# A change to a kernel

A Trainium2 kernel in Tile for eight cores. Each change is traced through the code before it is run; then its result is given, and at the end why.

## The inputs

From the reference program:

~~~python
D_MODEL = 1024
BATCH = 1
SEQ = 512
DEPTH = 2
GRID_W = 64
CTX_LEN = 256
N_MIXERS = 2
N_HEADS = 16
QK_NOPE_DIM = 64
QK_ROPE_DIM = 32
V_HEAD_DIM = 64
Q_LORA_RANK = 512
KV_LORA_RANK = 256
ROPE_THETA = 10000.0
Q_BLOCK = 128
CONV_WIDTH = 31
N_EXPERTS = 64
TOP_K = 6
N_GROUPS = 8
TOPK_GROUPS = 4
EXPERT_DIM = 256
SHARED_DIM = 256
ROUTED_SCALE = 2.5
EXPERT_BLOCK = 128
NORM_EPS = 1e-6
kernel_name = "hybrid_mla_conformer_moe_dit"
_drawn_inputs = setup_float32
def setup_float32(seed: int = 0) -> dict:
    key = jax.random.key(0)
    ks = iter(jax.random.split(key, 40))
    f32 = jnp.float32
    D = D_MODEL
    n_mla = (DEPTH + N_MIXERS - 1) // N_MIXERS
    n_conv = DEPTH // N_MIXERS
    def nrm(shape, scale):
        return jax.random.normal(next(ks), shape, f32) * scale
    def gain(shape):
        return 1.0 + nrm(shape, 0.1)
    return {
        "x": nrm((BATCH, SEQ, D), 1.0),
        "c": nrm((BATCH, D), 1.0),
        "ctx": nrm((BATCH, CTX_LEN, D), 1.0),
        "c_ctx": nrm((D,), 1.0),
        "mod_w": nrm((DEPTH, D, 6 * D), 0.5 * D ** -0.5),
        "mod_b": nrm((DEPTH, 6 * D), 0.02),
        "norm_mix_w": gain((DEPTH, D)),
        "norm_ffn_w": gain((DEPTH, D)),
        "mla_wq_a": nrm((n_mla, D, Q_LORA_RANK), D ** -0.5),
        "mla_q_norm": gain((n_mla, Q_LORA_RANK)),
        "mla_wq_b": nrm((n_mla, Q_LORA_RANK, N_HEADS * (QK_NOPE_DIM + QK_ROPE_DIM)), Q_LORA_RANK ** -0.5),
        "mla_wkv_a": nrm((n_mla, D, KV_LORA_RANK + QK_ROPE_DIM), D ** -0.5),
        "mla_kv_norm": gain((n_mla, KV_LORA_RANK)),
        "mla_wkv_b": nrm((n_mla, KV_LORA_RANK, N_HEADS * (QK_NOPE_DIM + V_HEAD_DIM)), KV_LORA_RANK ** -0.5),
        "mla_wo": nrm((n_mla, N_HEADS * V_HEAD_DIM, D), (N_HEADS * V_HEAD_DIM) ** -0.5),
        "conv_pw1_w": nrm((n_conv, D, 2 * D), D ** -0.5),
        "conv_pw1_b": nrm((n_conv, 2 * D), 0.02),
        "conv_dw_w": nrm((n_conv, CONV_WIDTH, D), CONV_WIDTH ** -0.5),
        "conv_dw_b": nrm((n_conv, D), 0.02),
        "conv_norm_w": gain((n_conv, D)),
        "conv_norm_b": nrm((n_conv, D), 0.02),
        "conv_pw2_w": nrm((n_conv, D, D), D ** -0.5),
        "conv_pw2_b": nrm((n_conv, D), 0.02),
        "router_w": nrm((DEPTH, D, N_EXPERTS), D ** -0.5),
        "router_bias": nrm((DEPTH, N_EXPERTS), 0.01),
        "exp_w1": nrm((DEPTH, N_EXPERTS, D, EXPERT_DIM), D ** -0.5),
        "exp_w3": nrm((DEPTH, N_EXPERTS, D, EXPERT_DIM), D ** -0.5),
        "exp_w2": nrm((DEPTH, N_EXPERTS, EXPERT_DIM, D), EXPERT_DIM ** -0.5),
        "shared_w1": nrm((DEPTH, D, SHARED_DIM), D ** -0.5),
        "shared_w3": nrm((DEPTH, D, SHARED_DIM), D ** -0.5),
        "shared_w2": nrm((DEPTH, SHARED_DIM, D), SHARED_DIM ** -0.5),
        "final_norm_w": gain((D,)),
    }
def setup_float32(seed=0):
    import zlib
    import numpy as np
    out = dict(_drawn_inputs(seed))
    spreads = {}
    factors = {'conv_pw1_b': 4.622, 'conv_dw_b': 3.816, 'conv_norm_b': 4.478, 'conv_pw2_b': 3.299}
    for name, (base, spread) in spreads.items():
        noise = np.random.default_rng([zlib.crc32(name.encode()), seed]).standard_normal(out[name].shape)
        drawn = base * np.exp(spread * noise) if base else spread * noise
        out[name] = __import__('jax').numpy.asarray(drawn.astype(out[name].dtype))
    for name, factor in factors.items():
        out[name] = (out[name] * factor).astype(out[name].dtype)
    return out
def setup_inputs():
    return {k: jnp.asarray(v).astype(jnp.bfloat16) for k, v in setup_float32(0).items()}
~~~

## The kernel

This version passes the check below. Parts that the changes do not touch are left out, as marked.

~~~python
import numpy as np
import ml_dtypes
from concourse import mybir
import concourse.bass as bass
ALL8 = ("core_a", "core_b", "hbm")
BF = mybir.dt.bfloat16
F32 = mybir.dt.float32
I32 = mybir.dt.int32
ACT = mybir.ActivationFunctionType
OP = mybir.AluOpType
AX = mybir.AxisListType
RG = [list(range(8))]
EPS = 1e-6
PT = 22
NB = 5
W = 128 * NB
def input_shard_spec():
    return {
        "x": (None, ALL8, None),
        "ctx": (None, ALL8, None),
        "mod_w": (None, None, ALL8),
        "mod_b": (None, ALL8),
# ... lines 23 to 30 left out
def _consts():
    ident = np.eye(128, dtype=np.float32)
# ... lines 33 to 37 left out
    col = np.tile(np.arange(64, dtype=np.float32), 8)
# ... lines 39 to 50 left out
    iota = np.tile(np.arange(1, 129, dtype=np.float32), (128, 1))
    big = np.concatenate([ident, sel.reshape(128, 256), tri, iota, qtab, qtab2], axis=1)
    return big.astype(ml_dtypes.bfloat16)
def _ktab():
    row = np.repeat(np.arange(8, dtype=np.float32), 64)
    col = np.tile(np.arange(64, dtype=np.float32), 8)
    inv = (10000.0 ** (-np.arange(0, 16, 2, dtype=np.float32) / 16)).astype(np.float32)
    ar, ac = row[:, None] * inv, col[:, None] * inv
    ang = np.concatenate([ar, ar, ac, ac], axis=-1).astype(np.float32)
    sgn = np.where(np.arange(32) % 16 < 8, -1.0, 1.0).astype(np.float32)
    t = np.zeros((8, 96, 64), np.float32)
    t[:, 0:64, 0:32] = np.cos(ang).reshape(8, 64, 32)
    t[:, 0:64, 32:64] = (np.sin(ang) * sgn).reshape(8, 64, 32)
    t[:, 64:96, 0:32] = 1.0
    return t.reshape(768, 64)
def kernel(tc, ins, outs):
    nc = tc.nc
    from contextlib import ExitStack
    with ExitStack() as es:
        _body(tc, nc, ins, outs, es)
def _body(tc, nc, ins, outs, es):
    V, S, G, T, SP = nc.vector, nc.scalar, nc.gpsimd, nc.tensor, nc.sync
# ... lines 73 to 75 left out
    def phase(name):
        if stack:
            stack.pop().close()
        from contextlib import ExitStack
        e = ExitStack()
        cur[0] = e.enter_context(tc.sbuf_pool(name=name, bufs=1, reuse_waits="tile"))
        stack.append(e)
    wpool = es.enter_context(tc.sbuf_pool(name="wexp", bufs=6))
    pp = es.enter_context(tc.psum_pool(name="ps", bufs=4))
    def sb(shape, dt, name, tag=None, bufs=None, p=None):
        return (p or cur[0]).tile(list(shape), dt, name=name, tag=tag or name, bufs=bufs or 1)
    def big(name):
        return pp.tile([128, 1024], F32, name=name, tag="big", bufs=2)
    def mid(shape, dt, name):
        return pp.tile(list(shape), dt, name=name, tag="mid", bufs=4)
# ... lines 91 to 93 left out
    def after(dma, *ops):
        for op in ops:
            tc.add_manual_dep(dma.ins, op.ins.name,
                              mybir.DependencyInfo(mybir.DependencyClass.Sync, mybir.DependencyReason.DATA),
                              reason="load order")
        return dma
    def rows(ap1d):
        return ap1d.rearrange("(n c) -> n c", c=128)
    def rows2(ap2d):
        return ap2d.rearrange("l (n c) -> (l n) c", c=128)
# ... lines 104 to 123 left out
    def load_modw(l, *gate):
        src = ins["mod_w"][l].rearrange("(k p) n -> p k n", p=128)
        for k in range(0, 8, 4):
            after(SP.dma_start(out=modw[l][:, k:k + 4, :], in_=src[:, k:k + 4, :]), *gate)
    load_modw(0)
    ident = kc[:, 0:128]
    sel = kc[:, 128:384].rearrange("p (q m) -> p q m", q=4)
    tri = kc[:, 384:512]
    iota1 = kc[:, 512:640]
    kca = sb([128, 1024], BF, "kca")
    qtabs = (kca[:, 0:512], kca[:, 512:1024])
# ... lines 135 to 143 left out
    def load_att(*gate):
        wqsrc = ins["mla_wq_b"][0].rearrange("(k p) (h n) -> p k h n", p=128, h=2)
        b1 = ins["conv_pw1_b"][0].rearrange("(s n) -> s n", s=2)
        for o, i_ in ((wqa[:], ins["mla_wq_a"][0].rearrange("(k p) n -> p k n", p=128)),
                      (ktl[:], kten[bass.ds(pid * 96, 96), :]),
                      *((wkvb[:, :, s_, h, :], ins["mla_wkv_b"][0].rearrange("(k p) (h s n) -> p k h s n", p=128, h=2, s=2)[:, :, h, s_, :])
                        for s_ in range(2) for h in range(2)),
# ... lines 151 to 158 left out
                      (vecs_b[32:33, :], rows(ins["conv_dw_b"][0])),
                      (vecs_b[33:35, :], b1[:, bass.ds(pid * 128, 128)]),
                      (dww[:], ins["conv_dw_w"][0])):
            after(SP.dma_start(out=o, in_=i_), *gate)
# ... lines 163 to 170 left out
    def load_shared(l, *gate):
        w1, w3, w2 = shw[l]
        for o, i_ in ((w1[:], ins["shared_w1"][l].rearrange("(k p) n -> p k n", p=128)),
                      (w3[:], ins["shared_w3"][l].rearrange("(k p) n -> p k n", p=128)),
                      (w2[:], ins["shared_w2"][l].rearrange("(k p) n -> p k n", p=128))):
            after(SP.dma_start(out=o, in_=i_), *gate)
    def load_expert(l, e, *gate):
        w1 = wpool.tile([128, 8, 256], BF, name=f"ew1_{l}_{e}", tag="ew1")
        w3 = wpool.tile([128, 8, 256], BF, name=f"ew3_{l}_{e}", tag="ew3")
        w2 = wpool.tile([128, 2, 1024], BF, name=f"ew2_{l}_{e}", tag="ew2")
        for t, n in ((w1, "exp_w1"), (w3, "exp_w3"), (w2, "exp_w2")):
            after(SP.dma_start(out=t[:], in_=ins[n][l, e].rearrange("(k p) n -> p k n", p=128)), *gate)
        return w1, w3, w2
    identf = sb([128, 128], F32, "identf", p=perm)
    V.tensor_copy(identf[:], ident)
    negh = sb([128, 1], F32, "negh", p=perm)
    ones_f = sb([128, 1], F32, "ones_f", p=perm)
# ... lines 188 to 194 left out
    def rstd_of(ss, n, D, name):
        t = sb([n, 1], F32, name + "_t", tag="rs_t", bufs=2)
        V.tensor_scalar(t[:], ss, 1.0 / D, EPS, op0=OP.mult, op1=OP.add)
        r = sb([n, 1], F32, name + "_r", tag="rs_r", bufs=2)
        rstd_last[0] = G.tensor_tensor(r[:], t[:], negh[0:n, :], op=OP.pow)
        return r
    def rms_rstd(src, n, D, name):
        junk = sb([n, D], BF, name + "_j", tag="junk")
        ss = sb([n, 1], F32, name + "_s", tag="rs_s", bufs=2)
        S.activation(junk[:], src, ACT.Square, accum_out=ss[:])
        return rstd_of(ss[:], n, D, name)
    def resid(half_ps, g, xprev, name):
        xn = sb([64, 1024], F32, name, tag="xs", bufs=2, p=perm)
        ssq = sb([64, 2], F32, name + "_q", tag="ssq", bufs=2, p=perm)
        junk = sb([64, 1024], BF, name + "_k", tag="junk")
        for n in range(2):
            o, c_ = half_ps(n), slice(n * 512, n * 512 + 512)
            V.tensor_tensor(xn[:, c_], o, g[:, c_], op=OP.mult)
            V.tensor_tensor(xn[:, c_], xn[:, c_], xprev[:, c_], op=OP.add)
            S.activation(junk[:, c_], xn[:, c_], ACT.Square, scale=1.0 / 32.0, accum_out=ssq[:, n:n + 1])
        return xn, ssq
    def rstd_ms(ssq, name):
        t = sb([64, 1], F32, name + "_t", tag="rs_t", bufs=2)
        V.tensor_scalar(t[:], ssq[:, 0:1], ssq[:, 1:2], EPS, op0=OP.add, op1=OP.add)
        r = sb([64, 1], F32, name + "_r", tag="rs_r", bufs=2)
        G.tensor_tensor(r[:], t[:], negh[0:64, :], op=OP.pow)
        return r
    vT = sb([128, 85], F32, "vT", p=perm)
    vps = mid([128, 50], BF, "vps")
    T.transpose(vps[:], va_[:], ident[0:50, 0:50])
    V.tensor_copy(vT[:, 0:50], vps[:])
    th = sb([128, 16], F32, "th")
# ... lines 227 to 249 left out
            (r,) = cc.sems
            cc.remote_dma_broadcast_einops(every[:], mine[:].rearrange("p a b -> p (a b)"), remote_sem=r,
                                           repeat="R p f -> S p R f")
            cc.wait_inc(r, 16, acquire=[every[:]])
        got_mod.append(got)
        mods.append(every[:].rearrange("p r (j v) -> p (r j) v", v=nv))
    do_mod(0, 2)
    def mv(l, chunk, v=0):
        return mods[l][:, chunk * 8:(chunk + 1) * 8, v]
    def scale_of(l, chunk, wcol, name, v=0):
        t = sb([128, 8], F32, name, tag="sc", bufs=3, p=perm)
        V.scalar_tensor_tensor(t[:], mv(l, chunk, v), 1.0, vT[:, wcol:wcol + 8], op0=OP.add, op1=OP.mult)
        return t
    gates = {}
    def do_gate(l, i, *gate):
        gI = sb([128, 8, 128], BF, f"gI{l}{i}", tag="gI")
        after(G.tensor_tensor(gI[:], ident.unsqueeze(1).to_broadcast([128, 8, 128]),
                              mv(l, (2, 5)[i]).unsqueeze(2).to_broadcast([128, 8, 128]), op=OP.mult), *gate)
        g = sb([64, 1024], BF, f"gate{l}{i}", tag="gate", bufs=3, p=perm)
        for h in range(2):
            ps = mid([64, 512], F32, f"gps{l}{i}{h}")
            T.matmul(ps[:], ones64[:], gI[:, 4 * h:4 * h + 4, :], start=True, stop=True)
            S.activation(g[:, h * 512:(h + 1) * 512], ps[:], ACT.Copy)
        gates[l, i] = g
    def spin(out, rhs, n, *gate):
        m, w = out.shape[0], out.shape[1]
        for i in range(n):
            after(T.matmul(out, ident[:, 0:m], rhs[:, 0:w], start=True, stop=True), *(gate if i == 0 else ()))
    ones_b = sb([128, 128], BF, "ones_b", p=perm)
    G.memset(ones_b[:], 1.0)
    iota8 = sb([128, 8], F32, "iota8", p=perm)
# ... lines 281 to 287 left out
    hps = pp.tile([128, 8, 96], BF, name="hps", tag="big", bufs=2)
    for k in range(8):
        T.transpose(hps[:, k, :], xh[:, k * 128:(k + 1) * 128], ident[0:96, 0:96])
    s1x = scale_of(0, 1, 28, "s1x", 0)
    s1c = scale_of(0, 1, 28, "s1c", 1)
# ... lines 293 to 300 left out
    for half in (0, 1):
        o, i_ = 8 * half, 8 * (1 - half)
        S.activation(wkva[:, :, 288:320].rearrange("p k (b n) -> p k b n", b=2)[:, :, :, o:o + 8],
                     wkva[:, :, 256:288].rearrange("p k (b n) -> p k b n", b=2)[:, :, :, i_:i_ + 8], ACT.Copy)
    kvps = mid([96, 320], F32, "kvps")
    spin(kvps[:], modw[0][:, 0, :], 12, got_mod[0])
# ... lines 307 to 309 left out
    for k in range(8):
        after(T.matmul(qps[:], hT[:, k, 0:64], wqa[:, k, :], start=(k == 0), stop=(k == 7)), *([got_kv] if k == 0 else []))
    rkv = rms_rstd(kvps[:, 0:256], 96, 256, "nkv")
    rq = rms_rstd(qps[:], 64, 512, "nq")
# ... lines 314 to 327 left out
    for k in range(3):
        T.transpose(tps[:, k, :], ckv[:, k * 128:(k + 1) * 128], ident[0:96, 0:96])
    for k in range(2):
        V.tensor_scalar(lat[:, 256 + 96 * k:352 + 96 * k], tps[:, k, :], vT[:, 48 + k:49 + k], None, op0=OP.mult)
# ... lines 332 to 335 left out
    for k in range(4):
        T.transpose(tq[:, k, :], cq[:, k * 128:(k + 1) * 128], ident[0:64, 0:64])
    got_q = V.tensor_tensor(lat[:, 0:256].rearrange("p (k t) -> p k t", k=4), tq[:],
                    vT[:, 44:48].unsqueeze(2).to_broadcast([128, 4, 64]), op=OP.mult)
    latA = sb([128, 8, 544], BF, "latA")
    with tc.collective(replica_groups=RG, shared_outs=[latA[:]], sems=2) as cc:
        r1, r2 = cc.sems
        cc.remote_dma_broadcast_einops(latA[:, :, 256:544], lat[:, 256:544], remote_sem=r1, repeat="R p f -> S p R f")
        cc.remote_dma_broadcast_einops(latA[:, :, 0:256], lat[:, 0:256], remote_sem=r2, repeat="R p f -> S p R f")
        cc.wait_inc(r1, 16, acquire=[latA[:, :, 256:544]])
        cc.wait_inc(r2, 16, acquire=[latA[:, :, 0:256]])
    def ckvT(k):
        return latA[:, :, 256 + 96 * k:352 + 96 * k]
# ... lines 349 to 353 left out
        after(SP.dma_start(out=rwt[l][:], in_=ins["router_w"][l].rearrange("(k p) n -> p k n", p=128)), got_lat)
        after(SP.dma_start(out=rbias[l][:], in_=ins["router_bias"][l:l + 1, :].to_broadcast([64, 64])), got_lat)
    after(SP.dma_start(out=wo[:], in_=ins["mla_wo"][0].rearrange("(k p) n -> p k n", p=128)), got_lat)
# ... lines 357 to 364 left out
    kpv = kps[:].rearrange("p (a b) -> p a b", a=2)[:, :, 0:384]
    S.activation(kT[0][0:64, :].rearrange("p (a b) -> p a b", a=2), kpv[0:64], ACT.Copy)
    V.tensor_copy(kT[1][64:128, :].rearrange("p (a b) -> p a b", a=2), kpv[64:128])
    qT = []
# ... lines 369 to 379 left out
    for i in range(0, 6, 3):
        vp = mid([128, 3, 128], F32, f"vp{i}")
        for j in range(3):
            for k in range(2):
                T.matmul(vp[:, j, :], ckv_c[:, k, (i + j) * 128:(i + j + 1) * 128], wkvb[:, k, 1].rearrange("p h n -> p (h n)"),
                         start=(k == 0), stop=(k == 1))
        S.activation(vv[:, i:i + 3, :], vp[:], ACT.Copy)
    rwf = []
    for l in range(2):
# ... lines 389 to 391 left out
    O = sb([128, 4, 128], BF, "O")
    def scores(h, qi):
        sp = big(f"sp{h}{qi}")
        for half in range(2):
            T.matmul(sp[:, half * 512:half * 512 + 384], qT[h][:, qi * 128:(qi + 1) * 128],
                     kT[h][:, half * 384:(half + 1) * 384], start=True, stop=True)
        spv = sp[:].rearrange("p (a b) -> p a b", a=2)[:, :, 0:384]
        nm = sb([128, 1], F32, f"nm{h}{qi}", tag="nm", bufs=3)
        V.tensor_reduce(nm[:], spv, axis=AX.XY, op=OP.max, negate=True)
        P = sb([128, 768], BF, f"P{h}{qi}", tag="P", bufs=3)
        sm = sb([128, 1], F32, f"sm{h}{qi}", tag="sm", bufs=3)
        S.activation(P[:].rearrange("p (a b) -> p a b", a=2), spv, ACT.Exp, bias=nm[:], accum_out=sm[:])
        return P, sm
    def values(h, qi, P, sm):
        pt = mid([128, 6, 128], BF, f"pt{h}{qi}")
        for j in range(6):
            got_p = T.transpose(pt[:, j, :], P[:, j * 128:(j + 1) * 128], ident)
        pts = sb([128, 6, 128], BF, f"pts{h}{qi}", tag="pts", bufs=3)
        (S.copy if qi % 2 else V.tensor_copy)(pts[:], pt[:])
        ri = sb([128, 1], F32, f"ri{h}{qi}", tag="ri", bufs=3)
        V.reciprocal(ri[:], sm[:])
        op_ = mid([128, 512], F32, f"op{h}{qi}")
        spin(op_[:, 64:512], qT[0][:], 2, got_p)
        for j in range(6):
            T.matmul(op_[:, 0:64], pts[:, j, :], vv[:, j, h * 64:(h + 1) * 64], start=(j == 0), stop=(j == 5))
        V.tensor_scalar(O[:, qi, h * 64:(h + 1) * 64], op_[:, 0:64], ri[:], None, op0=OP.mult)
    def do_bias(l):
        ps = mid([64, 64], F32, f"bps{l}")
        for k in range(8):
            T.matmul(ps[:], mv(l, 3)[:, k:k + 1].to_broadcast([128, 64]), rwf[l][:, k, :], start=(k == 0), stop=(k == 7))
        t = sb([64, 64], F32, f"bR{l}", p=perm)
        V.tensor_copy(t[:], ps[:])
        u_ = sb([64, 64], F32, f"rb5{l}", p=perm)
        V.tensor_scalar(u_[:], rbias[l][:], 0.5, None, op0=OP.add)
        return t, u_
    todo = [(h, qi) for h in range(2) for qi in range(4)]
    pend = None
    for h, qi in todo:
# ... lines 430 to 433 left out
        if (h, qi) == (0, 3):
            vps2 = mid([128, 35], BF, "vps2")
            after(T.transpose(vps2[:], vecs_b[:], ident[0:35, 0:35]), got_lat)
            V.tensor_copy(vT[:, 50:85], vps2[:])
            dps = mid([128, 31], BF, "dps")
            after(T.transpose(dps[:], dww[:], ident[0:31, 0:31]), got_lat)
            dwT = sb([128, 31], F32, "dwT", p=perm)
            V.tensor_copy(dwT[:], dps[:])
# ... lines 442 to 448 left out
    for qi in range(4):
        T.transpose(ot[:, qi, :], O[:, qi, :], ident)
    oT = sb([128, 8, 64], BF, "oT")
    got_o = V.tensor_copy(oT[:].rearrange("p s t -> p (s t)"), ot[:].rearrange("p q t -> p (q t)"))
# ... lines 453 to 456 left out
        cc.wait_inc(r, 16, acquire=[aT[:]])
    aps = big("aps")
    spin(aps[0:64, 0:512], wo[:, 0, :], 4, got_o)
    def wo_half(n):
        o = aps[0:64, n * 512:(n + 1) * 512]
        for k in range(8):
            T.matmul(o, aT[:, k, :], wo[:, k, n * 512:(n + 1) * 512], start=(k == 0), stop=(k == 7))
        return o
    got_att = V.tensor_copy(sb([1, 1], BF, "aflag")[:], aT[0:1, 0, 0:1])
    ex0 += [load_expert(0, e, got_att) for e in range(2, 5)]
    xq = resid(wo_half, gates[0, 0], xt[0:64, :], "xa0")
    phase("moe0")
    yTP = sb([128, 8, W + 128], BF, "yTP", tag="modw", p=perm)
    G.memset(yTP[:], 0.0)
    p1 = sb([128, 1], F32, "p1", p=perm)
    V.scalar_tensor_tensor(sb([128, 128], BF, "p1j")[:], ident, 1.0, iota1, op0=OP.mult, op1=OP.mult, accum_out=p1[:])
    got_hi = [None]
    def norm_T(xs_, ssq, l, sccol_chunk, shchunk, wcol, name, router=None):
        ps = mid([128, 8, 64], F32, name + "_ps")
        for k in range(8):
            T.transpose(ps[:, k, :], xs_[:, k * 128:(k + 1) * 128], identf[0:64, 0:64])
        sc_ = scale_of(l, sccol_chunk, wcol, name + "_sc")
        rs = rstd_ms(ssq, name)
        hsc = sb([128, 8, 64], F32, name + "_hs", tag="hsc")
        V.tensor_tensor(hsc[:], ps[:], sc_[:].unsqueeze(2).to_broadcast([128, 8, 64]), op=OP.mult)
        extra = router(hsc, rs) if router is not None else None
        rp = mid([128, 64], F32, name + "_rp")
        T.matmul(rp[:], rs[:].to_broadcast([64, 128]), identf[0:64, 0:64], start=True, stop=True)
        h32 = sb([128, 8, 64], F32, name + "_h32", tag="h32")
        V.tensor_tensor(h32[:], hsc[:], rp[:].unsqueeze(1).to_broadcast([128, 8, 64]), op=OP.mult)
        hi = sb([128, 8, 64], BF, name + "_hi", tag="hhi", bufs=1)
        got_hi[0] = V.tensor_tensor(hi[:], h32[:], mv(l, shchunk).unsqueeze(2).to_broadcast([128, 8, 64]), op=OP.add)
        return hi, extra
    def moe(l, xq, experts, hook=None):
        xs_, ssq = xq
        bR, rb5 = rbs[l]
        def router(hsc, rs):
            lg = mid([64, 64], F32, f"lg{l}")
            for k in range(8):
                T.matmul(lg[:], hsc[:, k, :], rwf[l][:, k, :], start=(k == 0), stop=(k == 7))
            lx = sb([64, 64], F32, f"lx{l}", tag="lx")
            V.scalar_tensor_tensor(lx[:], lg[:], rs[:], bR[:], op0=OP.mult, op1=OP.add)
            th_ = sb([64, 64], F32, f"tanh{l}", tag="tanh")
            S.activation(th_[:], lx[:], ACT.Tanh, scale=0.5)
            return th_
        hi, th_ = norm_T(xs_, ssq, l, 4, 3, 50 + 8 * l, f"m{l}", router)
        htp = mid([64, 1024], BF, f"htp{l}")
        for k in range(8):
            T.transpose(htp[:, k * 128:(k + 1) * 128], hi[:, k, :], ident)
        ht = sb([64, 1024], BF, f"ht{l}", tag="junk")
        S.copy(ht[:], htp[:])
        hA = sb([128, 4, 1024], BF, f"hA{l}", tag="hA")
        se = sb([64, 64], F32, f"sel{l}", tag="sel")
# ... lines 510 to 527 left out
        ws = sb([64, 1], F32, f"ws{l}", tag="ws")
        V.scalar_tensor_tensor(wu[:], sm_[:], e8[:, 5:6], sc_[:], op0=OP.is_ge, op1=OP.mult, accum_out=ws[:])
        wr = sb([64, 1], F32, f"wr{l}", tag="wr")
        V.reciprocal(wr[:], ws[:])
# ... lines 532 to 534 left out
        with tc.collective(replica_groups=RG, shared_outs=[hA[:], wl[:]], sems=2) as cc:
            r1, r2 = cc.sems
            cc.remote_dma_broadcast_einops(wl[:], wt[:], remote_sem=r2, rearrange="R (p q) (S e) -> S (R p) q e", sizes={"q": 4, "S": 8})
            cc.remote_dma_broadcast_einops(hA[:], ht[:], remote_sem=r1, repeat="R (p q) f -> S (R p) q f", sizes={"q": 4})
            cc.wait_inc(r2, 16, acquire=[wl[:]])
            cc.wait_inc(r1, 16, acquire=[hA[:]])
        w1, w3, w2 = shw[l]
        sha = mid([128, 4, 64], F32, f"sha{l}")
        for f in range(4):
            w = (w1, w3)[f // 2]
            for k in range(8):
                T.matmul(sha[:, f, :], w[:, k, (f % 2) * 128:(f % 2) * 128 + 128], hi[:, k, :],
                         start=(k == 0), stop=(k == 7))
        ss_ = sb([128, 2, 64], F32, f"ss{l}", tag="ss")
        S.activation(ss_[:], sha[:, 0:2, :], ACT.Silu)
        shh = sb([128, 2, 64], BF, f"shh{l}", tag="shh")
        V.tensor_tensor(shh[:], ss_[:], sha[:, 2:4, :], op=OP.mult)
        xgt = [sb([128, 8, 128], BF, f"xg{l}{i}") for i in range(3)]
        sat = [(sb([128, 2, 128], F32, f"sa{l}{i}"), sb([128, 2, 128], F32, f"sb{l}{i}")) for i in range(2)]
        for t in xgt + [t for p_ in sat for t in p_]:
            G.memset(t[:], 0.0)
        mb = sb([128, 4, 8], BF, f"mb{l}", tag="mb")
        V.tensor_scalar(mb[:], wl[:], 0.0, None, op0=OP.is_gt)
        psp = mid([128, 4, 8], F32, f"psp{l}")
        T.matmul(psp[:], tri, mb[:], start=True, stop=False)
        for d in (1, 2, 3):
            T.matmul(psp[:, d:4, :], ones_b[:], mb[:, 0:4 - d, :], start=False, stop=(d == 3))
        posm = sb([128, 4, 8], F32, f"posm{l}", tag="posm")
        V.scalar_tensor_tensor(posm[:], psp[:], 1.0, mb[:], op0=OP.add, op1=OP.mult)
        cnp = mid([128, 8], F32, f"cnp{l}")
        for q in range(4):
            T.matmul(cnp[:], ones_b[:], mb[:, q, :], start=(q == 0), stop=(q == 3))
        mw = sb([128, 4, 6, 8], BF, f"mw{l}", tag="mw")
        G.memset(mw[:], 0.0)
        for q in range(4):
            G.tensor_copy(mw[:, q, q, :], p1[:].to_broadcast([128, 8]))
        V.tensor_copy(mw[:, :, 4, :], wl[:])
        V.tensor_tensor(mw[:, :, 5, :], wl[:], mw[:, :, 4, :], op=OP.subtract)
        metaP = sb([6, W + 128], F32, f"metaP{l}", tag="metaP")
        G.memset(metaP[:], 0.0)
        cnt = sb([128, 8], F32, f"cnt{l}", tag="cnt")
        V.tensor_copy(cnt[:], cnp[:])
# ... lines 577 to 592 left out
        def pick(uc, nm, *gate):
# ... lines 594 to 597 left out
            rr = sb([128, 8], F32, f"rr{nm}", tag="rr", bufs=2)
            off = sb([128, 1], F32, f"off{nm}", tag="off", bufs=2)
            after(V.tensor_scalar(rr[:], exf[:], uc, None, op0=OP.subtract), *gate)
            V.scalar_tensor_tensor(rr[:], rr[:], -128.0, fe[:], op0=OP.mult, op1=OP.mult, accum_out=off[:])
            pe = sb([128, 4, 8], F32, f"pe{nm}", tag="pe", bufs=2)
            V.tensor_tensor(pe[:], posm[:], fe[:].unsqueeze(1).to_broadcast([128, 4, 8]), op=OP.mult)
            pu = sb([128, 4], F32, f"pu{nm}", tag="pu", bufs=2)
            V.tensor_reduce(pu[:], pe[:], axis=AX.X, op=OP.add)
            V.tensor_scalar(pu[:], pu[:], off[:], None, op0=OP.subtract)
            ei = sb([128, 1], F32, f"ei{nm}", tag="ei", bufs=2)
            V.scalar_tensor_tensor(rr[:], iota8[:], 1.0, fe[:], op0=OP.mult, op1=OP.mult, accum_out=ei[:])
            eii = sb([1, 1], I32, f"eii{nm}", tag="eii", bufs=2)
            V.tensor_copy(eii[:], ei[0:1, :])
            nu = sb([128, 1], F32, f"nu{nm}", tag="nu", bufs=2)
            V.scalar_tensor_tensor(rr[:], cnt[:], 1.0, fe[:], op0=OP.mult, op1=OP.mult, accum_out=nu[:])
            nui = sb([1, 1], I32, f"nui{nm}", tag="nui", bufs=2)
            V.tensor_scalar(nu[:], nu[:], off[:], None, op0=OP.subtract)
            V.tensor_scalar(nui[:], nu[0:1, :], 1.0, 128.0, op0=OP.max, op1=OP.min)
            return fe, pu, eii, nui, nu
        def load_extra(eii, nm):
            ev = SP.value_load(eii[0:1, 0:1], min_val=0, max_val=7)
            a1 = wpool.tile([128, 8, 256], BF, name=f"xw1{nm}", tag="ew1")
            a3 = wpool.tile([128, 8, 256], BF, name=f"xw3{nm}", tag="ew3")
            a2 = wpool.tile([128, 2, 1024], BF, name=f"xw2{nm}", tag="ew2")
            for t, n in ((a1, "exp_w1"), (a3, "exp_w3"), (a2, "exp_w2")):
                SP.dma_start(out=t[:], in_=ins[n][l, bass.ds(ev, 1)].rearrange("o (k p) n -> p (o k) n", p=128))
            return a1, a3, a2
        def onehot(pcols, nm, bufs=5, gate=()):
            oh = sb([128, 4, 128], BF, f"oh{nm}", tag="oh", bufs=bufs)
            for q in range(4):
                after(V.tensor_scalar(oh[:, q, :], iota1, pcols(q), None, op0=OP.is_equal), *gate)
            return oh
        def slotw(oh, fe, nm):
            wp_ = mid([128, 2, 8], F32, f"wp{nm}")
            for q in range(4):
                T.matmul(wp_[:], oh[:, q, :], mw[:, q, 4:6, :], start=(q == 0), stop=(q == 3))
            jk = sb([128, 2, 8], F32, f"jk{nm}", tag="jk", bufs=2)
            ws_ = sb([128, 1], F32, f"wsl{nm}", tag="wsl", bufs=3)
            V.scalar_tensor_tensor(jk[:], wp_[:], 1.0, fe[:].unsqueeze(1).to_broadcast([128, 2, 8]),
                                   op0=OP.mult, op1=OP.mult, accum_out=ws_[:])
            return ws_
        def ohT_of(oh, nm, tag="ohT", bufs=9):
            tp = mid([128, 4, 128], BF, f"tp{nm}")
            for q in range(4):
                T.transpose(tp[:, q, :], oh[:, q, :], ident)
            o = sb([128, 4, 128], BF, f"ohT{nm}", tag=tag, bufs=bufs)
            S.copy(o[:], tp[:])
            return o
        def extent(ap, idx):
            regs = {}
            for key, eng in (("T", T), ("S", S), ("V", V)):
                n = ap[key] if isinstance(ap, dict) else eng.value_load(ap, min_val=1, max_val=128)
                ra, r4, r2 = (eng.shape_register(idx + i) for i in range(3))
                if key == "T":
                    eng.move_shape([ra], [[(1, n)]])
                else:
                    eng.move_shape([r4, r2], [[(1, n), (128, 4)], [(1, n), (128, 2)]])
                regs[key] = (ra, r4, r2)
            return regs
        def gather(oh, rg, nm):
            gp = big(f"gp{nm}")
            gv = gp[:].rearrange("p (k n) -> p k n", k=8)
            r1 = rg["T"][0]
            for k in range(8):
                for q in range(4):
                    T.matmul(gv[:, k, :].shape_from_register(r1), hA[:, q, k * 128:(k + 1) * 128],
                             oh[:, q, :].shape_from_register(r1), start=(q == 0), stop=(q == 3))
            xg = xgt[gather.i % 3]
            gather.i += 1
            g = V.tensor_copy(xg[:, 0:4, :].shape_from_register(rg["V"][1]), gv[:, 0:4, :].shape_from_register(rg["V"][1]))
            S.activation(xg[:, 4:8, :].shape_from_register(rg["S"][1]), gv[:, 4:8, :].shape_from_register(rg["S"][1]), ACT.Copy)
            return xg, g
        gather.i = 0
        def ffn1(xg, w, rg, nm):
            ab = mid([128, 4, 128], F32, f"ab{nm}")
            r1 = rg["T"][0]
            for s_ in range(2):
                for f in range(2):
                    for k in range(8):
                        T.matmul(ab[:, 2 * s_ + f, :].shape_from_register(r1), w[s_][:, k, f * 128:(f + 1) * 128],
                                 xg[:, k, :].shape_from_register(r1), start=(k == 0), stop=(k == 7))
            sa, sb_ = sat[ffn1.i % 2]
            ffn1.i += 1
            S.activation(sa[:].shape_from_register(rg["S"][2]), ab[:, 0:2, :].shape_from_register(rg["S"][2]), ACT.Silu)
            V.tensor_copy(sb_[:].shape_from_register(rg["V"][2]), ab[:, 2:4, :].shape_from_register(rg["V"][2]))
            hid = sb([128, 2, 128], BF, f"hid{nm}", tag="hid", bufs=2)
            ffn1.op = V.tensor_tensor(hid[:], sa[:], sb_[:], op=OP.mult)
            return hid
        ffn1.i = 0
        def ffn2(hid, w, sw, nm, tag="Y", ybufs=9):
            Y = sb([128, 1024], BF, f"Y{nm}", tag=tag, bufs=ybufs)
            for n in range(2):
                yb = mid([128, 512], F32, f"yb{nm}{n}")
                for f in range(2):
                    T.matmul(yb[:], hid[:, f, :], w[2][:, f, n * 512:(n + 1) * 512], start=(f == 0), stop=(f == 1))
                if n == 0:
                    S.activation(Y[:, 0:512], yb[:], ACT.Copy, scale=sw[:])
                else:
                    V.tensor_scalar(Y[:, 512:1024], yb[:], sw[:], None, op0=OP.mult)
            return Y
        def ffn2t(hid, w, rg, off, nm):
            yq = big(f"yq{nm}")
            yv = yq[:].rearrange("p (c n) -> p c n", c=8)
            r1 = rg["T"][0]
            for c in range(8):
                for f in range(2):
                    T.matmul(yv[:, c, :], w[2][:, f, c * 128:(c + 1) * 128], hid[:, f, :], start=(f == 0), stop=(f == 1))
            S.activation(yTP[:, :, bass.ds(off, 128)], yv, ACT.Copy)
        uc0 = sb([128, 1], F32, f"uc0{l}", tag="uc0")
        G.memset(uc0[:], 0.0)
        ohs, rgs, xgs, offs = [], [], [], []
        nclx = sb([1, 18], I32, f"nclx{l}", tag="nclx")
        def begin(e):
            if e < 2:
                rgs.append(extent(ncl[0:1, e:e + 1], 3 * e))
            g = gather(ohs[e], rgs[e], f"{l}{e}")
            xgs.append(g[0])
            return g[1]
        def counts(es, gate):
            a, b = 2 * es[0], 2 * es[-1] + 2
            src = nui8[0:1, :] if es[0] == 8 else nco[0:1, es[0]:es[-1] + 1, :].rearrange("o e k -> o (e k)")
            got = after(G.tensor_copy(nclx[0:1, a:b], src), gate)
            ns = {}
            for key, eng in (("T", mybir.EngineType.PE), ("V", V.engine), ("S", S.engine)):
                lo = es if key == "S" or es[0] > 1 else [e for e in es if e > 1]
                ap = nclx[0:1, a:b]
                if key != "S":
                    ap = nclx[0:1, 2 * lo[0]:b].rearrange("o (e k) -> o e k", k=2)[:, :, 0]
                _, vals = nc.values_load_multi_w_load_instructions(ap, engines=[eng], min_val=0, max_val=W if key == "S" else 128)
                ns[key] = vals if key != "S" else vals[0::2][-len([e for e in es if e > 1]):]
                if key == "S":
                    offs.extend(vals[1::2])
            for i, e in enumerate(e for e in es if e > 1):
                loaded[e] = {k: v[i] for k, v in ns.items()}
            return got
        loaded = {}
        def meta(e):
            mt = mid([6, 128], F32, f"mt{l}{e}")
            for q in range(4):
                T.matmul(mt[:], mw[:, q, :, e] if e < 8 else mwx[:, q, :], ohs[e][:, q, :], start=(q == 0), stop=(q == 3))
            S.copy(metaP[:, bass.ds(offs[e], 128)], mt[:])
        ohP, wP = [], []
        def packed_oh(b):
            pm = mid([128, 6], F32, f"pm{l}{b}")
            T.transpose(pm[:], metaP[:, b * 128:(b + 1) * 128], identf[0:6, 0:6])
            pq = sb([128, 6], F32, f"pq{l}{b}", tag="pq", bufs=NB)
            V.tensor_copy(pq[:], pm[:])
            w_ = sb([128, 1], F32, f"wP{l}{b}", tag="wP", bufs=NB)
            V.tensor_tensor(w_[:], pq[:, 4:5], pq[:, 5:6], op=OP.add)
            o = sb([128, 4, 128], BF, f"ohP{l}{b}", tag="ohP", bufs=NB)
            for q in range(4):
                V.tensor_scalar(o[:, q, :], iota1, pq[:, q:q + 1], None, op0=OP.is_equal)
            ohP.append(o); wP.append(w_)
        def next_oh(e, *gate):
            if e < 8:
                ohs.append(onehot(lambda q, e=e: posm[:, q, e:e + 1], f"{l}{e}", gate=gate))
            elif e == 8:
                ohs.append(onehot(lambda q: pu[:, q:q + 1], f"{l}x"))
        next_oh(0)
        sp_ = mid([128, 512], F32, f"spin{l}")
        spin(sp_[:], shw[l][0][:].rearrange("p k n -> p (k n)"), 5, got_w)
        got_x = begin(0)
        next_oh(1)
        begin(1)
        next_oh(2, got_x)
        exl = list(experts)
        for e in range(9):
            nm = f"{l}{e}"
            if e == 0 and len(exl) == 5:
                exl.append(load_expert(l, 5, got_x))
            if e + 6 < 8:
                exl.append(load_expert(l, e + 6))
            elif e + 6 == 8:
                exl.append(load_extra(eii, f"{l}x"))
            if hook is not None:
                hook(e, got_x)
            hid = ffn1(xgs[e], exl[e], rgs[e], nm)
            if e == 0:
                got_h0 = ffn1.op
                got_n = counts((0, 1, 2), got_x)
                rgs.append(extent(loaded[2], 6))
                meta(0)
                meta(1)
# ... lines 781 to 814 left out
                V.tensor_reduce(mwf[:], mwt[:], axis=AX.X, op=OP.add)
                mwx = sb([128, 4, 6], BF, f"mwx{l}", tag="mwx")
                V.tensor_copy(mwx[:], mwf[:])
            next_oh(e + 3, got_x)
            if e + 2 < 9:
                begin(e + 2)
                meta(e + 2)
            ffn2t(hid, exl[e], rgs[e], offs[e], nm)
            if e + 3 < 9:
                g_ = {0: (3, 4, 5), 2: (6, 7), 4: (8,)}.get(e)
                if g_:
                    counts(g_, got_h0 if e else got_x)
                rgs.append(extent(loaded[e + 3], 3 * (e + 3)))
            for b in {7: (0, 1, 2), 8: (3, 4)}.get(e, ()):
                packed_oh(b)
        yp = sb([128, 4, 1024], BF, f"yp{l}", tag="yp")[:]
        G.memset(yp, 0.0)
        nxv = nc.values_load(nx[0:1, 0:1], min_val=0, max_val=32)
        with tc.If(nxv > 0):
            with tc.For_i(0, nxv, 1):
                V.tensor_scalar(uc[:], uc[:], 1.0, None, op0=OP.add)
                fe2, pu2, eii2, nui2, _ = pick(uc[:], f"{l}o")
                xw2 = load_extra(eii2, f"{l}o")
                oh2 = onehot(lambda q: pu2[:, q:q + 1], f"{l}o")
                rg2 = extent(nui2[0:1, 0:1], 27)
                hid2 = ffn1(gather(oh2, rg2, f"{l}o")[0], xw2, rg2, f"{l}o")
                Y2 = ffn2(hid2, xw2, slotw(oh2, fe2, f"{l}o"), f"{l}o", "Yo", 1)
                oT2 = ohT_of(oh2, f"{l}o", "ohTo", 1)
                for n in range(2):
                    for q in range(4):
                        cb = mid([128, 512], F32, f"cbo{l}{q}{n}")
                        T.matmul(cb[:], oT2[:, q, :], Y2[:, n * 512:(n + 1) * 512], start=True, stop=True)
                        V.tensor_tensor(yp[:, q, n * 512:(n + 1) * 512], yp[:, q, n * 512:(n + 1) * 512], cb[:], op=OP.add)
        Ys = []
        for b in range(NB):
            yt = mid([128, 8, 128], BF, f"yt{l}{b}")
            for c in range(8):
                T.transpose(yt[:, c, :], yTP[:, c, b * 128:(b + 1) * 128], ident)
            Y = sb([128, 8, 128], BF, f"Y{l}{b}", tag="Y", bufs=NB)
            S.activation(Y[:, 0:4, :], yt[:, 0:4, :], ACT.Copy, scale=wP[b][:])
            V.tensor_scalar(Y[:, 4:8, :], yt[:, 4:8, :], wP[b][:], None, op0=OP.mult)
            Ys.append(Y[:].rearrange("p c n -> p (c n)"))
        ys = big(f"ys{l}")
        yrs = []
        for n in range(2):
            for q in range(4):
                cb = mid([128, 512], F32, f"cb{l}{q}{n}")
                for u in range(NB):
                    T.matmul(cb[:], ohP[u][:, q, :], Ys[u][:, n * 512:(n + 1) * 512], start=(u == 0), stop=(u == NB - 1))
                V.tensor_tensor(yp[:, q, n * 512:(n + 1) * 512], yp[:, q, n * 512:(n + 1) * 512], cb[:], op=OP.add)
            if n == 0:
                yr2 = sb([128, 2, 4, 512], BF, f"yr{l}", tag="hA")
            yr = yr2[:, n]
            with tc.collective(replica_groups=RG, shared_outs=[yr], sems=1) as cc:
                (r,) = cc.sems
                cc.remote_dma_broadcast_einops(yr, yp[:, :, n * 512:(n + 1) * 512], remote_sem=r,
                                               rearrange="R (S p) q f -> S (R p) q f", sizes={"S": 8})
                cc.wait_inc(r, 16, acquire=[yr])
            yrs.append(yr)
        def ysum(n):
            o = ys[0:64, n * 512:(n + 1) * 512]
            for f in range(2):
                T.matmul(o, shh[:, f, :], w2[:, f, n * 512:(n + 1) * 512], start=(f == 0), stop=False)
            for q in range(4):
                T.matmul(o, sel[:, q, :], yrs[n][:, q, :], start=False, stop=(q == 3))
            return o
# ... lines 881 to 885 left out
    def hook0(e, got):
        if e == 2:
            do_gate(0, 1)
        elif e == 3:
            for s_ in range(2):
                after(SP.dma_start(out=pw1[:, :, s_, :], in_=pw1src[:, :, s_, bass.ds(pid * 128, 128)]), got)
            after(SP.dma_start(out=pw2[:], in_=ins["conv_pw2_w"][0].rearrange("(k p) n -> p k n", p=128)), got)
        elif e == 6:
# ... lines 894 to 897 left out
        elif e == 8:
            ex1.extend(load_expert(1, e) for e in range(5))
    xq = moe(0, xq, ex0, hook0)
    ex1.append(load_expert(1, 5))
# ... lines 902 to 905 left out
    hi, _ = norm_T(*xq, 1, 1, 0, 36, "cv")
# ... lines 907 to 913 left out
    for j in range(PT):
        if j % 3 == 0:
            d_ = S.activation(diag[:, j, :], ident, ACT.Copy, scale=dwT[:, j:j + 1])
        else:
            d_ = V.tensor_scalar(diag[:, j, :], ident, dwT[:, j:j + 1], None, op0=OP.mult)
        after(d_, got_hi[0])
    hv = hC[:].rearrange("p r (k t) -> p k r t", k=8)
# ... lines 921 to 967 left out
    spin(ops_[0:64, 0:512], pw2[:, 0, :], 3, got_vo)
    spin(ops_[0:64, 0:512], pw2[:, 0, :], 5, got_vs)
    def pw2_half(n):
        o = ops_[0:64, n * 512:(n + 1) * 512]
        for k in range(8):
            T.matmul(o, sT[:, k, :], pw2[:, k, n * 512:(n + 1) * 512], start=(k == 0), stop=False)
        T.matmul(o, ones1[:], pw2b[:, n * 512:(n + 1) * 512], start=False, stop=True)
        return o
    xq = resid(pw2_half, gates[1, 0], xq[0], "xc1")
    phase("moe1")
    fnw = sb([64, 1024], BF, "fnw", tag="gate", bufs=3, p=perm)
    SP.dma_start(out=fnw[:], in_=ins["final_norm_w"][:].unsqueeze(0).to_broadcast([64, 1024]))
    xs, ssq = moe(1, xq, ex1)
    rsf = rstd_ms(ssq, "fin")
    oA = sb([64, 2, 8, 512], BF, "oA", tag="wo", p=perm)
    of = sb([64, 2, 512], BF, "of")
    for n in range(2):
        c_ = slice(n * 512, n * 512 + 512)
        V.scalar_tensor_tensor(of[:, n, :], xs[:, c_], rsf[:], fnw[:, c_], op0=OP.mult, op1=OP.mult)
    with tc.collective(replica_groups=RG, shared_outs=[oA[:]], sems=2) as cc:
        for n in range(2):
            cc.remote_dma_broadcast_einops(oA[:, n], of[:, n, :], remote_sem=cc.sems[n], repeat="R p f -> S p R f")
        for n in range(2):
            cc.wait_inc(cc.sems[n], 16, acquire=[oA[:, n]])
    ov = outs[0][0].rearrange("(r p) f -> p r f", r=8)
    for n in range(2):
        SP.dma_start(out=ov[:, :, n * 512:(n + 1) * 512], in_=oA[:, n])
    stack.pop().close()
~~~

## The check

Each version is built for the chip and then run in the instruction-level simulator with its race detector on. The run must end, and the outputs must be finite and agree with the reference within bounds. A version can fail by a data race, a semaphore race, a deadlock, NaN or inf, wrong values, a read of memory that it has not written, or a refusal by the build. The simulator fills memory that was never written with NaN and refuses most reads of bytes that still belong to an earlier tile. Tile gives a tile its slot at its first write; tiles of one tag take their slots in the order in which the code first writes them, while other ready work may be reordered; a deadlock over slots is found when the kernel is built.

## Change 1, to the kernel above

~~~diff
--- before.py
+++ after.py
@@ -262,7 +262,7 @@
         return t
     gates = {}
     def do_gate(l, i, *gate):
-        gI = sb([128, 8, 128], BF, f"gI{l}{i}", tag="gI")
+        gI = sb([128, 8, 128], BF, f"gI{l}{i}", tag="h32")
         after(G.tensor_tensor(gI[:], ident.unsqueeze(1).to_broadcast([128, 8, 128]),
                               mv(l, (2, 5)[i]).unsqueeze(2).to_broadcast([128, 8, 128]), op=OP.mult), *gate)
         g = sb([64, 1024], BF, f"gate{l}{i}", tag="gate", bufs=3, p=perm)
@@ -469,7 +469,7 @@
     yTP = sb([128, 8, W + 128], BF, "yTP", tag="modw", p=perm)
     G.memset(yTP[:], 0.0)
     p1 = sb([128, 1], F32, "p1", p=perm)
-    V.scalar_tensor_tensor(sb([128, 128], BF, "p1j")[:], ident, 1.0, iota1, op0=OP.mult, op1=OP.mult, accum_out=p1[:])
+    V.scalar_tensor_tensor(sb([128, 128], BF, "p1j", tag="lx")[:], ident, 1.0, iota1, op0=OP.mult, op1=OP.mult, accum_out=p1[:])
     got_hi = [None]
     def norm_T(xs_, ssq, l, sccol_chunk, shchunk, wcol, name, router=None):
         ps = mid([128, 8, 64], F32, name + "_ps")
@@ -551,7 +551,8 @@
         V.tensor_tensor(shh[:], ss_[:], sha[:, 2:4, :], op=OP.mult)
         xgt = [sb([128, 8, 128], BF, f"xg{l}{i}") for i in range(3)]
         sat = [(sb([128, 2, 128], F32, f"sa{l}{i}"), sb([128, 2, 128], F32, f"sb{l}{i}")) for i in range(2)]
-        for t in xgt + [t for p_ in sat for t in p_]:
+        yss = [sb([128, 8, 128], BF, f"ys{l}_{i}") for i in range(2)]
+        for t in xgt + [t for p_ in sat for t in p_] + yss:
             G.memset(t[:], 0.0)
         mb = sb([128, 4, 8], BF, f"mb{l}", tag="mb")
         V.tensor_scalar(mb[:], wl[:], 0.0, None, op0=OP.is_gt)
@@ -652,6 +653,8 @@
                     eng.move_shape([ra], [[(1, n)]])
                 else:
                     eng.move_shape([r4, r2], [[(1, n), (128, 4)], [(1, n), (128, 2)]])
+                    if key == "S":
+                        eng.move_shape([ra], [[(1, n), (128, 8)]])
                 regs[key] = (ra, r4, r2)
             return regs
         def gather(oh, rg, nm):
@@ -701,8 +704,13 @@
             r1 = rg["T"][0]
             for c in range(8):
                 for f in range(2):
-                    T.matmul(yv[:, c, :], w[2][:, f, c * 128:(c + 1) * 128], hid[:, f, :], start=(f == 0), stop=(f == 1))
-            S.activation(yTP[:, :, bass.ds(off, 128)], yv, ACT.Copy)
+                    T.matmul(yv[:, c, :].shape_from_register(r1), w[2][:, f, c * 128:(c + 1) * 128],
+                             hid[:, f, :].shape_from_register(r1), start=(f == 0), stop=(f == 1))
+            yst = yss[ffn2t.i % 2]
+            ffn2t.i += 1
+            S.activation(yst[:].shape_from_register(rg["S"][0]), yv.shape_from_register(rg["S"][0]), ACT.Copy)
+            G.tensor_copy(yTP[:, :, bass.ds(off, 128)], yst[:])
+        ffn2t.i = 0
         uc0 = sb([128, 1], F32, f"uc0{l}", tag="uc0")
         G.memset(uc0[:], 0.0)
         ohs, rgs, xgs, offs = [], [], [], []
@@ -717,25 +725,26 @@
             a, b = 2 * es[0], 2 * es[-1] + 2
             src = nui8[0:1, :] if es[0] == 8 else nco[0:1, es[0]:es[-1] + 1, :].rearrange("o e k -> o (e k)")
             got = after(G.tensor_copy(nclx[0:1, a:b], src), gate)
-            ns = {}
+            lo = [e for e in es if e > 1]
+            np_ = nclx[0:1, 2 * lo[0]:b].rearrange("o (e k) -> o e k", k=2)
+            op_ = nclx[0:1, a:b].rearrange("o (e k) -> o e k", k=2)
+            for e in lo:
+                loaded[e] = {}
             for key, eng in (("T", mybir.EngineType.PE), ("V", V.engine), ("S", S.engine)):
-                lo = es if key == "S" or es[0] > 1 else [e for e in es if e > 1]
-                ap = nclx[0:1, a:b]
-                if key != "S":
-                    ap = nclx[0:1, 2 * lo[0]:b].rearrange("o (e k) -> o e k", k=2)[:, :, 0]
-                _, vals = nc.values_load_multi_w_load_instructions(ap, engines=[eng], min_val=0, max_val=W if key == "S" else 128)
-                ns[key] = vals if key != "S" else vals[0::2][-len([e for e in es if e > 1]):]
-                if key == "S":
-                    offs.extend(vals[1::2])
-            for i, e in enumerate(e for e in es if e > 1):
-                loaded[e] = {k: v[i] for k, v in ns.items()}
+                _, vals = nc.values_load_multi_w_load_instructions(np_[:, :, 0], engines=[eng], min_val=1, max_val=128)
+                for e, v in zip(lo, vals):
+                    loaded[e][key] = v
+            _, vals = nc.values_load_multi_w_load_instructions(op_[:, :, 1], engines=[G.engine], min_val=0, max_val=W)
+            offs.extend(vals)
             return got
         loaded = {}
         def meta(e):
             mt = mid([6, 128], F32, f"mt{l}{e}")
             for q in range(4):
                 T.matmul(mt[:], mw[:, q, :, e] if e < 8 else mwx[:, q, :], ohs[e][:, q, :], start=(q == 0), stop=(q == 3))
-            S.copy(metaP[:, bass.ds(offs[e], 128)], mt[:])
+            ms = sb([6, 128], F32, f"ms{l}{e}", tag="ms", bufs=2)
+            S.copy(ms[:], mt[:])
+            G.tensor_copy(metaP[:, bass.ds(offs[e], 128)], ms[:])
         ohP, wP = [], []
         def packed_oh(b):
             pm = mid([128, 6], F32, f"pm{l}{b}")
@@ -761,6 +770,8 @@
         begin(1)
         next_oh(2, got_x)
         exl = list(experts)
+        yp = sb([128, 4, 1024], BF, f"yp{l}", tag="yp")[:]
+        G.memset(yp, 0.0)
         for e in range(9):
             nm = f"{l}{e}"
             if e == 0 and len(exl) == 5:
@@ -827,8 +838,6 @@
                 rgs.append(extent(loaded[e + 3], 3 * (e + 3)))
             for b in {7: (0, 1, 2), 8: (3, 4)}.get(e, ()):
                 packed_oh(b)
-        yp = sb([128, 4, 1024], BF, f"yp{l}", tag="yp")[:]
-        G.memset(yp, 0.0)
         nxv = nc.values_load(nx[0:1, 0:1], min_val=0, max_val=32)
         with tc.If(nxv > 0):
             with tc.For_i(0, nxv, 1):
@@ -838,8 +847,8 @@
                 oh2 = onehot(lambda q: pu2[:, q:q + 1], f"{l}o")
                 rg2 = extent(nui2[0:1, 0:1], 27)
                 hid2 = ffn1(gather(oh2, rg2, f"{l}o")[0], xw2, rg2, f"{l}o")
-                Y2 = ffn2(hid2, xw2, slotw(oh2, fe2, f"{l}o"), f"{l}o", "Yo", 1)
-                oT2 = ohT_of(oh2, f"{l}o", "ohTo", 1)
+                Y2 = ffn2(hid2, xw2, slotw(oh2, fe2, f"{l}o"), f"{l}o", "hsc", 1)
+                oT2 = ohT_of(oh2, f"{l}o", "hhi", 1)
                 for n in range(2):
                     for q in range(4):
                         cb = mid([128, 512], F32, f"cbo{l}{q}{n}")
@@ -980,7 +989,7 @@
     xs, ssq = moe(1, xq, ex1)
     rsf = rstd_ms(ssq, "fin")
     oA = sb([64, 2, 8, 512], BF, "oA", tag="wo", p=perm)
-    of = sb([64, 2, 512], BF, "of")
+    of = sb([64, 2, 512], BF, "of", tag="junk")
     for n in range(2):
         c_ = slice(n * 512, n * 512 + 512)
         V.scalar_tensor_tensor(of[:, n, :], xs[:, c_], rsf[:], fnw[:, c_], op0=OP.mult, op1=OP.mult)
~~~

### Trace

1. The hunks in order.
- `gI` moves from its own tag to tag `h32`.
- `p1j` moves to tag `lx`.
- `yss`: two new [128, 8, 128] BF tiles, zeroed by `G.memset`.
- `extent`: on S, register `ra` now gets shape `[(1, n), (128, 8)]`.
- `ffn2t`: the matmuls cover n columns; S evacuates n columns into `yst`; G copies 128 columns into `yTP` at `off`.
- `counts`: n is loaded on PE, V and S with bounds 1..128; offsets are loaded on G instead of S.
- `meta`: S copies `mt` into a new `ms` (bufs=2); G writes `metaP`.
- `yp` and its memset move ahead of the expert loop.
- `Y2` takes tag `hsc`, `oT2` takes `hhi`, `of` takes `junk`.

2. Tag sizes per partition.
- `gI` is 8·128·2 = 2048 B; `h32` is 8·64·4 = 2048 B.
- `p1j` is 256 B; `lx` is 64·4 = 256 B.
- `Y2` is 2048 B; `hsc` is 8·64·4 = 2048 B.
- `oT2` is 4·128·2 = 1024 B; `hhi` is 8·64·2 = 1024 B.
- `of` is 2·512·2 = 2048 B; `junk` is 2048 B.

No shared tag grows, and each of these requests one buffer on both sides.

3. Space balance. Added in each moe phase: `yss` 4096 + `ms` 2·512 = 5120 B. Removed in moe0: `Yo` 2048, `ohTo` 1024, `gI` 2048 and `p1j` 256 = 5376 B. Removed in moe1: `Yo` 2048, `ohTo` 1024 and `of` 2048 = 5120 B. The net is −256 and 0. `yp` existed already under its tag and only its first write moves.

4. Can a shared slot stall? `p1j` is written once, before `lx0`, and never read, so `lx0` waits only for that V op. `gI` for gate (0,1) comes in `hook0` at e == 2; `m0_h32` was last read by the V op that makes `hi`, long before. `hsc` is last read by the h32 product and the router matmuls. `hi` is last read by the `sha` matmuls; `ysum` uses `shh`, not `hi`. So `Y2` and `oT2`, first written inside the `If`, wait for accesses that lie before it in program order. `of` follows `ht1`, whose last reader is the `hA` broadcast, finished well before the final norm. Nothing waits on a later tile.

5. The `ffn2t` shapes. `r1` on T is `[(1, n)]`, applied to `yv[:, c, :]` and to `hid[:, f, :]`; output and moving operand both have n columns. Each c occupies 512 B, so four chunks share a bank; c=0 runs f=0, f=1 and closes before c=1 starts. The Trainium skill's PSUM page says that a first matmul clears the bits of the whole bank but not the data, so finished chunks keep their values. S reads `yv` with step 1 count n and step 128 count 8, exactly the written columns. `yst` has the same 128-element stride. S and T load the same n for an expert, so no unwritten PSUM column is read.

6. Is `rg["S"][0]` always set? Previously `ra` on S was fetched but not moved. Now `if key == "S": eng.move_shape([ra], ...)` runs in every `extent`, for e=0, 1 through `value_load` and for later e through the dict. Indices are 3e..3e+2, up to 26, and 27..29 in the overflow loop; no index is shared between experts of one layer.

7. G reads all 128 columns of `yst`. Who wrote columns n..127? `for t in xgt + [...] + yss: G.memset(t[:], 0.0)` did first. Trip e=0 uses slot 0, e=1 slot 1, e=2 slot 0 again, and e=8 slot 0. After e=0 with, say, n=50 and e=2 with n=40, columns 40..49 hold expert 0's values: finite, but wrong for those slots. Does that reach the output?

8. Follow the stale columns. G writes `yTP[:, :, off:off+128]`; expert e+1 starts at its own offset, which packing places after the kept columns, and overwrites the tail. Only the tail of e=8 survives. There `metaP` decides: for e=8 `mt` is `mwx` times `ohs[8]`, and a one-hot column past the count `nu` matches no `pu`, so the six rows are zero. `packed_oh` then compares `iota1` (1..128) with 0, giving zero rows, and `w_` is 0. The scale by `wP` makes 0 times a finite number. The values are harmless provided the write order is ascending.

9. Write order. All `yTP` copies are on G with a register offset, as are all `metaP` copies. The skill's GPSIMD page warns that consecutive Pool instructions are no barrier between Q7 cores when one reads what another core wrote. Here each core writes its own partitions in both instructions, and the overlap lies within a partition; Tile also tracks the overlapping writes to one tile. `yst` reuse at e+2 is a cross-engine hazard (S write after G read), and ordinary tile tracking adds that semaphore.

10. Operands on G. `yst` and `ms` are in SBUF, as are `yTP` and `metaP`; the PSUM sources `yv` and `mt` are read by S. No G op touches PSUM. The maximum offset is 640, and 640+128 = 768 = W+128, the width of both targets.

11. `counts`, first call es=(0,1,2): a=0, b=6, lo=[2]. `np_` covers elements 4:6, and `[:, :, 0]` gives one value, n of expert 2. `op_[:, :, 1]` gives elements 1, 3, 5, three offsets. Middle call (3,4,5): a=6, b=12, three of each. Last call (8,): a=16, b=18, one of each. `offs` reaches 3, 6, 8, 9 entries. `meta(2)` at e=0 and `meta(3)` at e=1 follow the calls that append their entries. `loaded[e]` gets T, V and S, which `extent` reads by those keys.

12. The bound `min_val=1` replaces 0. Does any n equal 0? The lines that fill `nco` are left out. `extent` already loads `ncl` with min 1, and `nui` is clamped with `OP.max` 1.0. With about 48 tokens per expert a zero is improbable for the eight experts' own counts; the printed lines show no violation.

13. `ms` rotation: meta(0), meta(1), then meta(2) reuses slot 0 after G's copy of meta(0). That copy needs only `offs[0]`, loaded on G before it. No cycle forms. `packed_oh` at e=7 follows meta(8), issued at e=6.

14. `yp` zeroed earlier: its next writers are the overflow adds and the combine adds, both later on V. Nothing printed touches tag `yp` in between.

15. Weighing. No fault was followed to a failure. The riskiest new access is G's 128-column copy of a partly refreshed `yst`; the memset of `yss` closes the unwritten-read question, and the zero `metaP` tail with `iota1` starting at 1 closes the value question. What remains are the unseen `nco` lines and the exactly balanced space in moe1. The forecast is that the version passes.

Verdict before the run: it passes the check (chance of passing: 82 in 100).

### Result

The version passed the check.

## Why change 1 passed

A near version was refused by the build:

~~~text
ValueError: Not enough space for pool "moe0" with 74.125 kb per partition, max_allocated=0 in MemoryType.SB. There was 68.71875 kb per partition left
Pool allocated at kernel.py:93
~~~

From that version to this one:

~~~diff
--- before.py
+++ after.py
@@ -263,5 +263,5 @@
     gates = {}
     def do_gate(l, i, *gate):
-        gI = sb([128, 8, 128], BF, f"gI{l}{i}", tag="gI")
+        gI = sb([128, 8, 128], BF, f"gI{l}{i}", tag="h32")
         after(G.tensor_tensor(gI[:], ident.unsqueeze(1).to_broadcast([128, 8, 128]),
                               mv(l, (2, 5)[i]).unsqueeze(2).to_broadcast([128, 8, 128]), op=OP.mult), *gate)
@@ -470,5 +470,5 @@
     G.memset(yTP[:], 0.0)
     p1 = sb([128, 1], F32, "p1", p=perm)
-    V.scalar_tensor_tensor(sb([128, 128], BF, "p1j")[:], ident, 1.0, iota1, op0=OP.mult, op1=OP.mult, accum_out=p1[:])
+    V.scalar_tensor_tensor(sb([128, 128], BF, "p1j", tag="lx")[:], ident, 1.0, iota1, op0=OP.mult, op1=OP.mult, accum_out=p1[:])
     got_hi = [None]
     def norm_T(xs_, ssq, l, sccol_chunk, shchunk, wcol, name, router=None):
@@ -743,5 +743,5 @@
             for q in range(4):
                 T.matmul(mt[:], mw[:, q, :, e] if e < 8 else mwx[:, q, :], ohs[e][:, q, :], start=(q == 0), stop=(q == 3))
-            ms = sb([6, 128], F32, f"ms{l}{e}", tag="ms", bufs=3)
+            ms = sb([6, 128], F32, f"ms{l}{e}", tag="ms", bufs=2)
             S.copy(ms[:], mt[:])
             G.tensor_copy(metaP[:, bass.ds(offs[e], 128)], ms[:])
@@ -848,6 +848,6 @@
                 rg2 = extent(nui2[0:1, 0:1], 27)
                 hid2 = ffn1(gather(oh2, rg2, f"{l}o")[0], xw2, rg2, f"{l}o")
-                Y2 = ffn2(hid2, xw2, slotw(oh2, fe2, f"{l}o"), f"{l}o", "Yo", 1)
-                oT2 = ohT_of(oh2, f"{l}o", "ohTo", 1)
+                Y2 = ffn2(hid2, xw2, slotw(oh2, fe2, f"{l}o"), f"{l}o", "hsc", 1)
+                oT2 = ohT_of(oh2, f"{l}o", "hhi", 1)
                 for n in range(2):
                     for q in range(4):
@@ -990,5 +990,5 @@
     rsf = rstd_ms(ssq, "fin")
     oA = sb([64, 2, 8, 512], BF, "oA", tag="wo", p=perm)
-    of = sb([64, 2, 512], BF, "of")
+    of = sb([64, 2, 512], BF, "of", tag="junk")
     for n in range(2):
         c_ = slice(n * 512, n * 512 + 512)
~~~

The riskiest place is SBUF space. Each moe phase gains `yss`, 2 × 2048 = 4096 B per partition, and `ms`. The near version differs only in the shown lines; there `ms` had `bufs=3`, so it added 4096 + 1536 = 5632 B and kept every old tag. Its message, for pool "moe0", asks 74.125 kb with 68.71875 kb left: short by 5.40625 kb, 5536 B.

The change takes back, in moe0, `gI` 2048, `p1j` 256, one `ms` buffer 512, `Yo` 2048 and `ohTo` 1024: 5888 B. That leaves about 68.375 kb, 352 B to spare. Against the earlier kernel the phase shrinks by 256 B.

The saving follows from the tag sizes: tiles of one tag share slots sized to the largest, so a tile that joins a tag of equal size costs nothing. `gI` in `h32`, `Y2` in `hsc`, `oT2` in `hhi` and `p1j` in `lx` fit exactly. Sharing is sound because, in the printed lines, each earlier holder's reads lie before the new first write.

The other risk, a read of never-written `yst` columns by `G.tensor_copy(yTP[:, :, bass.ds(off, 128)], yst[:])`, is met by the `G.memset` over `+ yss`. `of` in `junk` concerns moe1; no run that leaves out only this merge is shown.

On a chip. No chip run of this version is shown, and a pass in the simulator leaves that open.

The trace in hindsight. The forecast was right. Step 3 decided it: its sums, 5120 B added against 5376 B removed in moe0, recount correctly, and step 2's tag sizes support them. The near version's message adds what the trace lacked, the 68.71875 kb limit, and confirms that the balance mattered.

One clause of step 4 is very likely false: that `of` follows `ht1`. `resid` also uses tag `junk`, and the pair `xs, ssq` that `moe` returns has the form that `resid` gives, so a `junk` tile of `resid` most likely comes between them; the end of `moe` is not printed. The merge stays sound, since the printed `resid` only writes its `junk` and never reads it. Steps 8 and 12 rest on the unprinted lines that fill `nco`. The result shows that moe1 fits and that, for these inputs, neither the `nco` minima nor the offset order made the check fail. Step 15 names the `yst` copy as riskiest; the space balance was the nearer margin.

To carry over. When a change adds tiles to a nearly full pool and pays by merging tags, add up the bytes gained and freed for each phase separately, and check that each merged tile is no larger than its new tag and that the old holder's last use, read or write, comes earlier.
